# A change to a kernel

A Trainium2 kernel in raw Bass. Each change is traced through the code before it is run; then its result is given, and at the end why.

## The inputs

From the reference program:

~~~python
D_MODEL = 1024
BATCH = 1
SEQ = 256
DEPTH = 2
PLE_DIM = 256
NORM_EPS = 1e-6
MASK_VALUE = -1e30
SWA_Q_HEADS = 8
SWA_KV_HEADS = 2
SWA_HEAD_DIM = 64
SWA_WINDOW = 128
ROT_DIM = SWA_HEAD_DIM // 4
ROPE_THETA = 500000.0
GLA_HEADS = 4
GLA_DK = 64
GLA_DV = 128
GLA_GATE_RANK = 16
GLA_GATE_NORM = 16.0
GLA_CHUNK = 64
GDN_HEADS = 4
GDN_DK = 128
GDN_DV = 128
GDN_CONV = 4
GDN_CHUNK = 64
N_BRANCH = 3
N_GROUPS = 4
EXPERTS_PER_GROUP = 8
N_EXPERTS = N_GROUPS * EXPERTS_PER_GROUP
EXPERT_FF = 512
TOP_K = 2
MOE_BLOCK = 128
SWA_Q = SWA_Q_HEADS * SWA_HEAD_DIM
SWA_KV = SWA_KV_HEADS * SWA_HEAD_DIM
GLA_K = GLA_HEADS * GLA_DK
GLA_V = GLA_HEADS * GLA_DV
GDN_K = GDN_HEADS * GDN_DK
GDN_V = GDN_HEADS * GDN_DV
GDN_QKV = 2 * GDN_K + GDN_V
IN_SPLITS = (SWA_Q, SWA_KV, SWA_KV,
             GLA_K, GLA_K, GLA_V, GLA_GATE_RANK, GLA_V,
             GDN_QKV, GDN_HEADS, GDN_HEADS, GDN_V,
             N_BRANCH * D_MODEL)
IN_DIM = sum(IN_SPLITS)
~~~

The reference program's inputs, by name, type and shape:

~~~text
x: float32 [1, 256, 1024]
p: float32 [2, 1, 256, 256]
positions: int32 [1, 256]
attn_norm: float32 [2, 1024]
w_in: float32 [2, 1024, 7448]
q_norm: float32 [2, 64]
k_norm: float32 [2, 64]
sinks: float32 [2, 8]
gla_wa2: float32 [2, 16, 256]
gla_ba: float32 [2, 256]
gla_norm: float32 [2, 128]
gdn_conv: float32 [2, 4, 1536]
gdn_a_log: float32 [2, 4]
gdn_dt_bias: float32 [2, 4]
gdn_norm: float32 [2, 128]
w_br_a: float32 [2, 512, 1024]
w_br_b: float32 [2, 512, 1024]
w_br_c: float32 [2, 512, 1024]
w_o: float32 [2, 1024, 1024]
ffn_norm: float32 [2, 1024]
w_coarse: float32 [2, 1024, 4]
b_coarse: float32 [2, 4]
w_fine: float32 [2, 1024, 32]
b_fine: float32 [2, 32]
w_gate_e: float32 [2, 32, 1024, 512]
w_up_e: float32 [2, 32, 1024, 512]
w_down_e: float32 [2, 32, 512, 1024]
ple_norm: float32 [2, 1024]
w_ple_gate: float32 [2, 1024, 1024]
w_ple: float32 [2, 256, 1024]
~~~

## The kernel

This version passes the check below. Parts that the changes do not touch are left out, as marked.

~~~python
from contextlib import ExitStack
import numpy as np
import concourse.bass as bass
from concourse import mybir
F32 = mybir.dt.float32
I32 = mybir.dt.int32
ALU = mybir.AluOpType
ACT = mybir.ActivationFunctionType
AX = mybir.AxisListType
P = 128
D = 1024
SEQ = 256
T = SEQ // P
KT = D // P
EPS = 1e-6
BIG = 1e30
HEADS_A, KV_A, HD_A = 8, 2, 64
QK_A = (HEADS_A + KV_A) * HD_A
ROT = HD_A // 4
HALF = ROT // 2
H = 4
DK_B = 64
CHUNK = 64
RANK = 16
E = 32
GROUPS = 4
PER_GROUP = E // GROUPS
PAIRS = E // 2
FF = 512
FT = FF // P
CAP = 64
ROUNDS_MAX = 32
ROUNDS_LIMIT = PAIRS + 2 * SEQ // (CAP + 1)
PLE = 256
SLOT = 8 * 520
C_AQ, C_AK, C_BQ, C_BK, C_BV, C_LR, C_BR = 0, 512, 768, 1024, 1280, 1792, 1808
C_CQKV, C_BETA, C_CG, C_GATE = 2320, 3856, 3864, 4376
STATIC = [
# ... lines 39 to 48 left out
 J_GA0, J_WA, J_GA1, J_WO0, J_WO1, J_ROUTER, J_PG0, J_PG1, J_PLE) = range(24)
BEFORE_MOE = J_ROUTER + 1
NS = len(STATIC)
# ... lines 52 to 54 left out
LEVELS = 6
def _tables():
    t = {}
    t["ident"] = _s == _c
    t["causal"] = (_s <= _c) & _same
    t["after"] = (_s > _c) & _same
    t["chunk0"] = np.broadcast_to(_s < CHUNK, (P, P))
    t["chunk1"] = np.broadcast_to(_s >= CHUNK, (P, P))
    t["not_causal_big"] = np.where((_s <= _c) & _same, 0.0, BIG)
    for l in range(LEVELS):
        b = 1 << l
        t[f"level{l}"] = (_s // (2 * b) == _c // (2 * b)) & (_s // b % 2 == 0) & (_c // b % 2 == 1)
    t["ones"] = np.ones((P, P))
    t["before"] = _s < _c
    t["swa0"] = np.where(_c <= _s, 0.0, -BIG)
    k = np.arange(2 * P)[None, :]
    t["swa1"] = np.where((k > _s) & (k <= _s + P), 0.0, -BIG)
    t["pair_diag"] = (_s // DK_B) == (k // P)
    t["iota64"] = np.broadcast_to(np.arange(CAP), (P, CAP))
    t["iota32"] = np.broadcast_to(np.arange(ROUNDS_MAX), (P, ROUNDS_MAX))
    t["desc32"] = np.broadcast_to(E - np.arange(E), (P, E))
    t["desc4"] = np.broadcast_to(GROUPS - np.arange(GROUPS), (P, GROUPS))
    inv = (1.0 / (np.float32(500000.0) ** (np.arange(0, ROT, 2, dtype=np.float32) / np.float32(ROT))))
    t["inv_freq"] = np.broadcast_to(inv.astype(np.float32), (P, HALF))
    t["eps"] = np.full((P, 1), EPS)
    t["eps4"] = np.full((P, 1), 4 * EPS)
    t["one"] = np.ones((P, 1))
    at, off, parts = {}, 0, []
    for name, a in t.items():
        at[name] = (off, a.shape[1])
        off += a.shape[1]
        parts.append(np.asarray(a, np.float32))
    return at, np.concatenate(parts, 1)
TABLE_AT, TABLES = _tables()
ROWS = {"qk_gain": QK_A, "gla_norm": 128, "gdn_norm": 128, "sinks": HEADS_A, "dt_bias": H, "a_log": H,
        "b_router": 36}
ROW_AT, _o = {}, 0
for _n, _w in ROWS.items():
    ROW_AT[_n] = (_o, _w)
    _o += _w
ROW_N = _o
COLS = {"attn_norm": KT, "ffn_norm": KT, "ple_norm": KT, "conv": 48}
# ... lines 97 to 100 left out
COL_N = _o
class Signal:
    def __init__(self, sem, per):
        self.sem, self.per = sem, per
    def at(self, layer, k):
        return layer * self.per + k
def build(nc, a):
    with ExitStack() as ctx:
        _build(nc, a, ctx)
def _build(nc, a, ctx):
    L_N = a["x_layers"]
    def sb(name, shape, dt=F32):
        return ctx.enter_context(nc.sbuf_tensor(name, shape, dt))
    def signal(name, per=1):
        return Signal(ctx.enter_context(nc.semaphore(name)), per)
# ... lines 116 to 125 left out
    posi = sb("posi", [P, T], I32)
    small = sb("small", [P, 512])
    big_a = sb("big_a", [P, 14848])
    ps = ctx.enter_context(nc.psum_tensor("ps", [P, 8, 512], F32))
    class Arena:
        def __init__(self, ap):
            self.ap, self.off, self.size = ap, 0, ap.shape[1]
        def take(self, *dims, at=None):
            n = int(np.prod(dims))
            off = self.off if at is None else at
            if at is None:
                self.off += n
            assert off + n <= self.size, (off + n, self.size)
            v = self.ap[:, off:off + n]
            if len(dims) == 2:
                return v.rearrange("p (a b) -> p a b", a=dims[0])
            if len(dims) == 3:
                return v.rearrange("p (a b c) -> p a b c", a=dims[0], b=dims[1])
            return v
    A = Arena(big_a[:, :])
    scratch = Arena(ring[:, 3:6, :].rearrange("p s n -> p (s n)"))
    def table(name):
        o, n = TABLE_AT[name]
        return tab[:, o:o + n]
    def row(name):
        o, n = ROW_AT[name]
        return rows[:, o:o + n]
    def col(name):
        o, n = COL_AT[name]
        return cols[:, o:o + n]
    ident = table("ident")
    causal, after = table("causal"), table("after")
# ... lines 158 to 169 left out
    kg = scratch.take(T, 512)
    kd = scratch.take(T, 512)
    decT = scratch.take(T, 4, P)
    AT = scratch.take(T, 4, P)
    lower = scratch.take(T, 4, P)
    X = scratch.take(T, 4, P)
    XT = scratch.take(T, 4, P)
    Pm = scratch.take(T, 4, P)
    attG = scratch.take(T, 4, P)
    vnew = scratch.take(T, 512)
# ... lines 180 to 186 left out
    def in_h(i):
        return h_flat[:, 512 * i:512 * (i + 1)].rearrange("p (t n) -> p t n", t=T)
# ... lines 189 to 204 left out
    M = Arena(big_a[:, :])
# ... lines 206 to 237 left out
    def sm(*dims):
        n = int(np.prod(dims))
        v = small[:, so[0]:so[0] + n]
        so[0] += n
        assert so[0] <= 512
        if len(dims) == 2:
            return v.rearrange("p (a b) -> p a b", a=dims[0])
        if len(dims) == 3:
            return v.rearrange("p (a b c) -> p a b c", a=dims[0], b=dims[1])
        return v
# ... lines 248 to 252 left out
    beta = sm(T, H)
# ... lines 254 to 256 left out
    expG = sm(T, 4, H)
    negG = sm(T, H)
    betaG = sm(T, H)
# ... lines 260 to 263 left out
    den = sm(T, HEADS_A)
    esink = sm(T, HEADS_A)
    ra = [sm(T, 10, HALF) for _ in range(1)][0]
    so2 = sb("rope_tmp", [P, 3, T, 10, HALF])
    sso = sm(T, H)
    gmx = sm(T)
    m1 = sm(T)
# ... lines 271 to 275 left out
    pk = sm(T)
    s_tab = signal("tables_loaded")
    s_x0 = signal("x_loaded")
    s_par = signal("params_loaded", 3)
    s_par_used = signal("params_used")
    s_pin = signal("ple_input_loaded")
    s_slot = [signal(f"slot{i}_loaded") for i in range(6)]
    s_static_used = signal("static_chunk_used", NS)
# ... lines 284 to 309 left out
    s_trc_p = signal("c_transposed", 4)
    s_trc = signal("c_transposed_taken", 4)
    s_qd = signal("q_decayed")
# ... lines 313 to 322 left out
    s_wu_p = signal("w_u_products", T)
    s_wu = signal("w_u_ready", T)
    s_ws = signal("w_state", 3)
    s_vn = signal("v_new_ready", 4)
# ... lines 327 to 337 left out
    s_mg = signal("merge_added", 12)
# ... lines 339 to 363 left out
    s_mT = signal("merged_taken", 4)
# ... lines 365 to 395 left out
    def plan(eng, L, at, lo, hi):
        return eng.value_load(tbl[0:1, bass.ds(L * 64 + at, 1)], min_val=lo, max_val=hi)
    block = ctx.enter_context(nc.Block())
    def slot_view(j):
        name, c0, n = STATIC[j]
        kt = {"w_br_a": 4, "w_br_b": 4, "w_br_c": 4, "w_ple": 2}.get(name, KT)
        return ring[:, j % 3, 0:kt * n].rearrange("p (k n) -> p k n", k=kt)
    def chunk_used(L, j):
        return L * NS + 3 + j + 1
    def slot_loaded(L, j):
        return 16 * (L * (NS // 3 + PAIRS) + j // 3 + 1 + (PAIRS if j >= BEFORE_MOE else 0))
    def pair_loaded(L, c, pair):
        if c < 3:
            return 16 * (L * (NS // 3 + PAIRS) + BEFORE_MOE // 3 + pair + 1)
        return 16 * (L * PAIRS + pair + 1)
    @block.sync
    def _(sp):
        sp.dma_start(tab[:, :], a["tables"]).then_inc(s_tab.sem, 16)
        sp.dma_start(posi[:, :], a["positions"].rearrange("(t p) -> p t", p=P),
                     allow_slow_non_contiguous=True).then_inc(s_tab.sem, 16)
        sp.dma_start(x[:, :, :], a["x"].rearrange("(t p) d -> p t d", p=P)).then_inc(s_x0.sem, 16)
        moe = {"w_gate_e": a["w_gate_e"].rearrange("l e (p k) n -> (l e) p (k n)", k=KT),
               "w_up_e": a["w_up_e"].rearrange("l e (p k) n -> (l e) p (k n)", k=KT),
               "w_down_e": a["w_down_e"].rearrange("l e (p k) n -> (l e) p (k n)", k=FT)}
        def one(ap, i):
            return ap[bass.ds(i, 1)]
        with sp.Fori(0, L_N) as L:
            sp.wait_ge(s_par_used.sem, s_par_used.at(L, 1))
            sp.dma_start(cols[:, :], one(a["cols"], L).rearrange("l p n -> (l p) n")).then_inc(s_par.sem, 16)
            sp.dma_start(rows[:, :], one(a["rows"], L).rearrange("l n -> (l n)").partition_broadcast(P)
                         ).then_inc(s_par.sem, 16)
            sp.dma_start(wa2[:, :], one(a["wa2"], L).rearrange("l k n -> (l k) n")).then_inc(s_par.sem, 16)
            def load_static(j):
                name, c0, n = STATIC[j]
                kt = slot_view(j).shape[1]
                src = one(a[name], L)[:, :, c0:c0 + n].rearrange("l (p k) n -> (l p) k n", k=kt)
                sp.dma_start(slot_view(j), src).then_inc(s_slot[j % 3].sem, 16)
            for j in range(BEFORE_MOE):
                if j != J_AQ:
                    sp.wait_ge(s_static_used.sem, chunk_used(L, j - 2 if j == J_BK else j - 3))
                load_static(j)
            def load_pair(i, c):
                name = ("w_gate_e", "w_up_e", "w_down_e")[c // 2]
                src = one(moe[name], L * E + 2 * i + c % 2).rearrange("l p n -> (l p) n")
                sp.dma_start(ring[:, c, 0:4096], src).then_inc(s_slot[c].sem, 16)
            for c in range(3):
                sp.wait_ge(s_static_used.sem, chunk_used(L, BEFORE_MOE + c - 3))
                load_pair(0, c)
            sp.wait_ge(s_mT.sem, s_mT.at(L, 4))
            for c in range(3, 6):
                load_pair(0, c)
            sp.wait_ge(s_tbl.sem, L + 1)
            total = plan(sp, L, ROUNDS_MAX + PAIRS - 1, 1, 4096)
            with sp.Fori(1, PAIRS) as i:
                done = plan(sp, L, ROUNDS_MAX - 1 + i, 1, 4096)
                for s, c in ((s_gate, 0), (s_gate, 1), (s_up, 2), (s_up, 3), (s_down, 4), (s_down, 5)):
                    if c % 2 == 0:
                        sp.wait_ge(s.sem, done)
                    load_pair(i, c)
            sp.wait_ge(s_gate.sem, total)
            load_static(J_PG0)
            load_static(J_PG1)
            sp.wait_ge(s_up.sem, total)
            load_static(J_PLE)
        for t in range(T):
            sp.wait_ge(s_pg.sem, 4 * L_N + (3 if t == 0 else 4))
            sp.dma_start(a["out"].rearrange("(t p) d -> p t d", p=P)[:, t, :], x[:, t, :]).then_inc(s_out.sem, 16)
        sp.wait_ge(s_out.sem, 16 * T)
    @block.gpsimd
    def _(pool):
        pool.memset(blrT[:, :], 1.0).then_inc(s_zero.sem, 1)
        with pool.Fori(0, L_N) as L:
            for l in range(LEVELS):
                for t in range(T):
                    if l == 0:
                        pool.wait_ge(s_A.sem, s_A.at(L, t + 1))
                    else:
                        pool.wait_ge(s_P_p.sem, s_P_p.at(L, 2 * (l - 1) + t + 1))
                    pool.tensor_tensor(lower[:, t], AT[:, t],
                                       table(f"level{l}").unsqueeze(1).broadcast_to([P, 4, P]),
                                       ALU.mult).then_inc(s_lv.sem, 1)
            pool.wait_ge(s_wo.sem, s_wo.at(L, 1))
            pool.dma_start(pin, a["p"][bass.ds(L, 1)].rearrange("l (t p) n -> p (l t) n", p=P)
                           ).then_inc(s_pin.sem, 16)
            pool.memset(ye, 0.0)
            pool.memset(selwT, 0.0).then_inc(s_init.sem, 1)
    @block.tensor
    def _(pe):
        mm = nc.tensor.matmul
        tr = nc.tensor.transpose
        for c in range(3):
            pe.sem_inc(s_static_used.sem, 1)
        pe.sem_inc(s_swT_p.sem, 1)
        pe.wait_ge(s_tab.sem, 32)
        with pe.Fori(0, L_N) as L:
            def transpose_h(n):
                for t in range(T):
                    pe.wait_ge(s_h.sem, s_h.at(L, n * T + t + 1))
                    for q in range(2):
                        for k in range(4):
                            last = tr(ps[:, 4 + 2 * t + q, k * P:(k + 1) * P], h[:, t, 4 * q + k:D:KT], ident)
                        last.then_inc(s_hTp.sem, 1)
            def token_major(j, t, bank, c0, n, at=0):
                w = slot_view(j)
                for k in range(w.shape[1]):
                    last = mm(ps[:, bank, at:at + n], hT[:, k, t * P:(t + 1) * P], w[:, k, c0:c0 + n],
                              start=(k == 0), stop=(k == w.shape[1] - 1))
                return last
            def need(j):
                pe.wait_ge(s_slot[j % 3].sem, slot_loaded(L, j))
            transpose_h(0)
            pe.wait_ge(s_hT.sem, s_hT.at(L, 4))
            def channel_group(g):
                need(J_CQ + g)
                w = slot_view(J_CQ + g)
                if g == 2:
                    pe.wait_ge(s_conv_y.sem, s_conv_y.at(L, 1))
                for m in range(4):
                    b = (0 if g % 2 == 0 else 6) + m // 2
                    for k in range(KT):
                        last = mm(ps[:, b, (m % 2) * SEQ:(m % 2 + 1) * SEQ], w[:, k, m * P:(m + 1) * P],
                                  hT[:, k, :], start=(k == 0), stop=(k == KT - 1))
                last.then_inc(s_static_used.sem, 1)
            def conv_transposes(g):
                pe.wait_ge(s_conv_s.sem, s_conv_s.at(L, g + 1))
                if g:
                    pe.wait_ge(s_ct.sem, s_ct.at(L, g))
                for t in range(T):
                    for m in range(4):
                        last = tr(ps[:, 2 + t, m * P:(m + 1) * P], conv_y[:, m, t * P:(t + 1) * P], ident)
                last.then_inc(s_ct_p.sem, 1)
# ... lines 527 to 564 left out
            def c_transposes(i, src, b, ready):
                ready()
                for t in range(T):
                    for hh in range(H):
                        last = tr(ps[:, b + t, hh * P:(hh + 1) * P], src[:, t, hh * P:(hh + 1) * P], ident)
                last.then_inc(s_trc_p.sem, 1)
            def k_ready():
                pe.wait_ge(s_kqn.sem, L + 1)
                pe.wait_ge(s_pj_act.sem, s_pj_act.at(L, 1))
                pe.wait_ge(s_G.sem, s_G.at(L, 2))
# ... lines 575 to 580 left out
            def kb_ready():
                pe.wait_ge(s_kb.sem, L + 1)
                pe.wait_ge(s_pj_dve.sem, s_pj_dve.at(L, 2))
            c_transposes(1, tmpk, 4, kb_ready)
            def q_ready():
                pe.wait_ge(s_trc.sem, s_trc.at(L, 1))
# ... lines 587 to 600 left out
            def qd_ready():
                pe.wait_ge(s_qd.sem, L + 1)
            c_transposes(3, ct[:, :, 0:512], 6, qd_ready)
            units = [(J_BK, 0), (J_BK, 1), (J_AQ, 0), (J_AQ, 1)]
            def unit(i):
                j, t = units[i]
                if t == 0:
                    need(j)
                    pe.wait_ge(s_pj_act.sem, s_pj_act.at(L, 2 + i // 2))
                last = token_major(j, t, t, 0, 512)
                if t == 1:
                    last.then_inc(s_static_used.sem, 1)
# ... lines 613 to 644 left out
            for t in range(T):
# ... lines 646 to 649 left out
                for hh in range(H):
                    last = mm(ps[:, 4 + t, hh * P:(hh + 1) * P], XT[:, t, hh, :],
                              ct[:, t, 1024 + hh * P:1024 + (hh + 1) * P], start=True, stop=True)
                last.then_inc(s_wu_p.sem, 1)
            def scan(n):
                t, r = n // 2, CHUNK * (n % 2)
                if n:
                    pe.wait_ge(s_S.sem, s_S.at(L, n))
                    m = CHUNK if r == 0 else P
                    for hh in range(H):
                        last = mm(ps[0:m, 6, hh * P:(hh + 1) * P], wT[:, hh, t * P:t * P + m], Sc[:, hh, :],
                                  start=True, stop=True)
                    last.then_inc(s_ws.sem, 1)
                if n == 0:
                    pe.wait_ge(s_wu.sem, s_wu.at(L, 2))
                if n:
                    for hh in range(H):
                        mm(ps[r:r + CHUNK, 2 + t, hh * P:(hh + 1) * P], qdT_c[:, hh, t * P + r:t * P + r + CHUNK],
                           Sc[:, hh, :], start=(hh == 0), stop=(hh == H - 1), skip_group_check=True)
                pe.wait_ge(s_vn.sem, s_vn.at(L, n + 1))
                if n < 3:
                    for hh in range(H):
                        last = mm(ps[:, 7, hh * P:(hh + 1) * P], kd[r:r + CHUNK, t, hh * P:(hh + 1) * P],
                                  vnew[r:r + CHUNK, t, hh * P:(hh + 1) * P], start=True, stop=True)
                    last.then_inc(s_ds.sem, 1)
                if r:
                    for half in range(2):
                        o = CHUNK * half
                        for hh in range(H):
                            last = mm(ps[o:o + CHUNK, 2 + t, hh * P:(hh + 1) * P], attG[:, t, hh, o:o + CHUNK],
                                      vnew[:, t, hh * P:(hh + 1) * P],
                                      start=(t == 0 and half == 0 and hh == 0), stop=(hh == H - 1), skip_group_check=True)
                    last.then_inc(s_oc.sem, 1)
            def gla_state_product(n):
                t, r = n // 2, CHUNK * (n % 2)
                b = 1 - n % 2
                if n == 2:
                    pe.wait_ge(s_Sb.sem, s_Sb.at(L, 1))
                for g in range(2):
                    last = mm(ps[:, b, g * 256:(g + 1) * 256], kdb[r:r + CHUNK, t, g * P:(g + 1) * P],
                              bt[r:r + CHUNK, t, 512 + g * 256:512 + (g + 1) * 256], start=True, stop=True)
                last.then_inc(s_du_p.sem, 1)
            scan(0)
            pe.wait_ge(s_lar.sem, L + 1)
            for t in range(T):
                mm(ps[:, 0, t * 256:(t + 1) * 256], causal, la[:, t, :], start=True, stop=True)
            for t in range(T):
# ... lines 697 to 725 left out
            for t in range(T):
# ... lines 727 to 740 left out
                last.then_inc(s_oc.sem, 1)
            def y_transposes(n):
                pe.wait_ge(s_y.sem, s_y.at(L, n + 1))
                for t in range(T):
                    for k in range(4):
                        last = tr(ps[:, 6 + t, k * P:(k + 1) * P], y_of[n][:, t, k:512:4], ident)
                last.then_inc(s_yT_p.sem, 1)
            def merge_gates(n, jg):
                need(jg)
                for t in range(T):
                    if n:
                        pe.wait_ge(s_mg.sem, s_mg.at(L, 4 * n + t - 1))
                    last = token_major(jg, t, t, 0, 512)
                last.then_inc(s_static_used.sem, 1)
            def branch_product(t, f, jg):
                w = slot_view(jg + 1)
                for k in range(4):
                    last = mm(ps[:, 2 + t, :], yT[:, k, t * P:(t + 1) * P], w[:, k, f * 512:(f + 1) * 512],
                              start=(k == 0), stop=(k == 3))
                return last
            def merge_first(n, jg):
                need(jg + 1)
                pe.wait_ge(s_yT.sem, s_yT.at(L, n + 1))
                for t in range(T):
                    branch_product(t, 0, jg).then_inc(s_gt_p.sem, 1)
            def merge_second(n, jg):
                need(jg + 2)
                pe.wait_ge(s_mg.sem, s_mg.at(L, 4 * n + 1))
                token_major(jg + 2, 0, 0, 0, 512)
                branch_product(0, 1, jg).then_inc(s_gt_p.sem, 1)
                pe.wait_ge(s_mg.sem, s_mg.at(L, 4 * n + 2))
                branch_product(1, 1, jg).then_inc(s_static_used.sem, 1)
                token_major(jg + 2, 1, 1, 0, 512).then_inc(s_static_used.sem, 1)
            merge_gates(0, J_GC0)
            y_transposes(0)
            merge_first(0, J_GC0)
            merge_second(0, J_GC0)
# ... lines 778 to 782 left out
                tr(ps[:, 6, t * P:(t + 1) * P], aq[:, t, 512:640], ident)
                last = tr(ps[:, 6, 256 + t * P:256 + (t + 1) * P], kswap[:, t, :], ident)
            last.then_inc(s_tra_p.sem, 1)
            merge_gates(1, J_GB0)
            def score(hh, t, out):
                r = HD_A * (hh % 2)
                kv = hh // (HEADS_A // KV_A)
                keys = (kTa if kv == hh % 2 else kTb)[r:r + HD_A, 0:P * (t + 1)]
                return mm(out, qT_a[r:r + HD_A, hh // 2, t * P:(t + 1) * P], keys, start=True, stop=True)
            pe.wait_ge(s_tra.sem, L + 1)
            for hh in range(HEADS_A):
                last = score(hh, 0, ps[:, 4 + hh % 2, (hh // 2) * P:(hh // 2 + 1) * P])
            last.then_inc(s_sc_p.sem, 1)
            y_transposes(1)
            merge_first(1, J_GB0)
            pe.wait_ge(s_sc.sem, s_sc.at(L, 1))
            for hh in range(HEADS_A):
                b = (6, 4)[hh % 2] + hh // 4
                last = score(hh, 1, ps[:, b, (hh // 2 % 2) * SEQ:(hh // 2 % 2 + 1) * SEQ])
            last.then_inc(s_sc_p.sem, 1)
            merge_second(1, J_GB0)
            merge_gates(2, J_GA0)
            pe.wait_ge(s_pe.sem, L + 1)
            for i in range(6):
                if i >= 4:
# ... lines 808 to 818 left out
                                  start=(kb == 0), stop=(kb == t))
                last.then_inc(s_pv.sem, 1)
            y_transposes(2)
            merge_first(2, J_GA0)
            merge_second(2, J_GA0)
            pe.wait_ge(s_mg.sem, s_mg.at(L, 12))
            for t in range(T):
                for q in range(2):
                    for k in range(4):
                        last = tr(ps[:, 4 + 2 * t + q, k * P:(k + 1) * P], merged[:, t, 4 * q + k:D:KT], ident)
                    last.then_inc(s_mT_p.sem, 1)
            pe.wait_ge(s_mT.sem, s_mT.at(L, 4))
            for f in range(2):
                need(J_WO0 + f)
                for t in range(T):
                    token_major(J_WO0 + f, t, 2 * f + t, 0, 512).then_inc((s_wo, s_static_used)[t].sem, 1)
            transpose_h(1)
            pe.wait_ge(s_hT.sem, s_hT.at(L, 8))
            need(J_ROUTER)
            for t in range(T):
                last = token_major(J_ROUTER, t, 6, 0, 36, at=64 * t)
            last.then_inc(s_static_used.sem, 1)
            pe.wait_ge(s_init.sem, L + 1)
            for t in range(T):
# ... lines 843 to 849 left out
            mm(ps[:, 7, 2 * E:3 * E], table("ones"), chosen[:, 0, :], start=True, stop=False)
            mm(ps[:, 7, 2 * E:3 * E], table("ones"), chosen[:, 1, :], start=False, stop=True).then_inc(s_pos_p.sem, 1)
            def gather():
                for k in range(KT):
                    for t in range(T):
                        last = mm(ps[:, 4 + k // 4, (k % 4) * P:(k % 4 + 1) * P], h[:, t, k:D:KT],
                                  sel[:, t].rearrange("p j s -> p (j s)"), start=(t == 0), stop=(t == T - 1))
                last.then_inc(s_ga.sem, 1)
            def scatter():
                for t in range(T):
                    for f in range(2):
                        last = mm(ps[:, 2 * t + f, :], selwT[:, t * P:(t + 1) * P], ye[:, f * 512:(f + 1) * 512],
                                  start=False, stop=False, skip_group_check=True)
                return last
# ... lines 864 to 919 left out
            for f in range(2):
                need(J_PG0 + f)
                for t in range(T):
# ... lines 923 to 927 left out
                    if t == 1:
                        last.then_inc(s_static_used.sem, 1)
                    for k in range(2):
                        last = mm(ps[:, b + 1, :], pinT[:, k, t * P:(t + 1) * P], w[:, k, f * 512:(f + 1) * 512],
                                  start=(k == 0), stop=(k == 1))
                    last.then_inc((s_pg_p if i < 3 else s_static_used).sem, 1)
    @block.scalar
    def _(act):
        def fn(*args, **kw):
            return nc.scalar.activation(*args, **kw)
        eps, one = table("eps"), table("one")
        def table_of(function):
            fn(warm[:, 0:1], one, function)
        act.wait_ge(s_trig.sem, 1)
        fn(cossin[:, :, :, :], cossin[:, :, :, :], ACT.Sin).then_inc(s_trigd.sem, 1)
        act.sem_inc(s_swT.sem, 1)
        act.sem_inc(s_hg.sem, 1)
        act.sem_inc(s_ye.sem, 1)
        act.wait_ge(s_x0.sem, 16)
        with act.Fori(0, L_N) as L:
            def rms_of_x(n):
                for t in range(T):
                    if n == 0:
                        act.wait_ge(s_pg.sem, 4 * L + 3 + t)
                    else:
                        act.wait_ge(s_x.sem, s_x.at(L, (n - 1) * T + t + 1))
                    fn(h[:, t, :], x[:, t, :], ACT.Square, accum_out=ss[:, t:t + 1])
                    act.drain()
                    fn(rms[:, t:t + 1], ss[:, t:t + 1], ACT.Sqrt, scale=1.0 / D, bias=eps).then_inc(s_ss.sem, 1)
            rms_of_x(0)
            table_of(ACT.Tanh)
            act.wait_ge(s_par.sem, 48 * (L + 1))
            fn(nea, row("a_log"), ACT.Exp)
            for g in range(3):
                act.wait_ge(s_conv_y.sem, s_conv_y.at(L, g + 1))
                fn(conv_e, conv_y, ACT.Tanh, scale=0.5).then_inc(s_conv_e.sem, 1)
                if g == 2:
                    act.wait_ge(s_static_used.sem, chunk_used(L, J_CG))
                    fn(ba.rearrange("p t n -> p (t n)"), ps[:, 6, 0:16], ACT.Copy).then_inc(s_beta_e.sem, 1)
                    fn(cg, ps[:, 4:6, :], ACT.Tanh, scale=0.5).then_inc(s_gexp.sem, 1)
# ... lines 968 to 970 left out
                fn(ct[:, :, g * 512:(g + 1) * 512], ps[:, 2:4, :], ACT.Copy, scale=0.5
                   ).then_inc(s_ct.sem, 1)
            act.wait_ge(s_static_used.sem, chunk_used(L, J_BVT))
            act.wait_ge(s_zero.sem, 1)
            fn(blrT[0:RANK, :], ps[0:RANK, 7, 0:SEQ], ACT.Copy)
# ... lines 976 to 980 left out
            act.wait_ge(s_nsq.sem, L + 1)
            fn(ssq, ssq, ACT.Sqrt, bias=eps).then_inc(s_nr.sem, 1)
            act.wait_ge(s_G_p.sem, L + 1)
            fn(expG.rearrange("p t a h -> p (t a h)"), ps[:, 6, 64:96], ACT.Exp).then_inc(s_G.sem, 1)
            fn(negG, ps[:, 6, 64:96].rearrange("p (t a) -> p t a", t=T)[:, :, 0:4], ACT.Copy, scale=-1.0
               ).then_inc(s_G.sem, 1)
            act.wait_ge(s_static_used.sem, chunk_used(L, J_BR))
            fn(br, ps[:, 4:6, :], ACT.Tanh, scale=0.5).then_inc(s_gexp.sem, 1)
            def take_c(i, dst, b):
                act.wait_ge(s_trc_p.sem, s_trc_p.at(L, i + 1))
                for t in range(T):
                    last = fn(dst[:, :, t * P:(t + 1) * P], ps[:, b + t, :].rearrange("p (h n) -> p h n", h=H),
                              ACT.Copy)
                last.then_inc(s_trc.sem, 1)
            take_c(0, kT_c, 6)
            act.drain()
            for t in range(T):
                act.wait_ge(s_dm.sem, s_dm.at(L, t + 1))
                for hh in range(H):
                    last = fn(decT[:, t, hh, :], decT[:, t, hh, :], ACT.Exp, bias=negG[:, t, hh:hh + 1])
                last.then_inc(s_dec.sem, 1)
            act.wait_ge(s_static_used.sem, chunk_used(L, J_AKV))
            fn(aq[:, :, 512:768], ps[:, 0:2, 0:256], ACT.Copy)
            fn(bt[:, :, 0:256], ps[:, 0:2, 256:512], ACT.Copy).then_inc(s_pj_act.sem, 1)
# ... lines 1005 to 1007 left out
            for l in range(LEVELS):
# ... lines 1009 to 1013 left out
                if l in (1, 3):
                    act.wait_ge(s_static_used.sem, chunk_used(L, J_BK + l // 2))
                    if l == 1:
                        last = fn(bt[:, :, 256:768], ps[:, 0:2, :], ACT.Copy)
# ... lines 1018 to 1024 left out
            for t in range(T):
                act.wait_ge(s_wu_p.sem, s_wu_p.at(L, t + 1))
                act.wait_ge(s_trc.sem, s_trc.at(L, 4))
                fn(wT[:, :, t * P:(t + 1) * P], ps[:, 2 + t, :].rearrange("p (h n) -> p h n", h=H), ACT.Copy)
                fn(u[:, t, :], ps[:, 4 + t, :], ACT.Copy).then_inc(s_wu.sem, 1)
            act.wait_ge(s_b_p.sem, L + 1)
            fn(eb.rearrange("p t n -> p (t n)"), ps[:, 0, :], ACT.Exp)
            fn(enb.rearrange("p t n -> p (t n)"), ps[:, 0, :], ACT.Exp, scale=-1.0)
# ... lines 1033 to 1037 left out
            def o_norm(n):
                act.wait_ge(s_on.sem, s_on.at(L, n + 1))
                fn(sso, sso, ACT.Sqrt, scale=4.0 / P, bias=table("eps4")).then_inc(s_onr.sem, 1)
            table_of(ACT.Sqrt)
            o_norm(0)
            o_norm(1)
            act.wait_ge(s_asq.sem, L + 1)
            fn(ssa, ssa, ACT.Sqrt, scale=1.0 / HD_A, bias=eps).then_inc(s_ar.sem, 1)
            def take_yT(n):
                act.wait_ge(s_yT_p.sem, s_yT_p.at(L, n + 1))
                for t in range(T):
                    last = fn(yT[:, :, t * P:(t + 1) * P], ps[:, 6 + t, :].rearrange("p (k n) -> p k n", k=4), ACT.Copy)
                last.then_inc(s_yT.sem, 1)
            def gate(i):
                if i % 4 < 3:
                    act.wait_ge(s_gt_p.sem, s_gt_p.at(L, 3 * (i // 4) + i % 4 + 1))
                else:
                    act.wait_ge(s_static_used.sem, chunk_used(L, J_GC1 + 3 * (i // 4)))
                if i >= 2:
                    act.wait_ge(s_mg.sem, s_mg.at(L, i - 1))
                fn(tmpA[:, i % 2, :], ps[:, i % 2, :], ACT.Tanh, scale=0.5).then_inc(s_gt_e.sem, 1)
            table_of(ACT.Tanh)
# ... lines 1060 to 1117 left out
            for i in range(4):
                if i < 3:
                    act.wait_ge(s_pg_p.sem, s_pg_p.at(L, i + 1))
                else:
                    act.wait_ge(s_static_used.sem, chunk_used(L, J_PLE))
                fn(gtmp[:, i % 2, :], ps[:, 2 * (i % 2), :], ACT.Tanh, scale=0.5).then_inc(s_pg_e.sem, 1)
            table_of(ACT.Sqrt)
    @block.vector
    def _(dve):
        v = nc.vector
        tt, ts, stt = v.tensor_tensor, v.tensor_scalar, v.scalar_tensor_tensor
        def over(ap, shape):
            return ap.broadcast_to(shape)
        dve.sem_inc(s_par_used.sem, 1)
        for _i in range(4):
            dve.sem_inc(s_pg.sem, 1)
        dve.wait_ge(s_tab.sem, 32)
        trig = so2[:, :, :, :, :].rearrange("p a t h n -> p (a t h n)")
        n_trig = 2 * T * HALF
        posf, kf2, ang2 = trig[:, 0:T], trig[:, 16:16 + n_trig], trig[:, 64:64 + n_trig]
        kf = kf2.rearrange("p (w t n) -> p w t n", w=2, t=T)
        ang = ang2.rearrange("p (w t n) -> p w t n", w=2, t=T)
        v.tensor_copy(posf, posi[:, :])
        dve.drain()
        for w in range(2):
            tt(ang[:, w], over(posf.unsqueeze(2), [P, T, HALF]), over(table("inv_freq").unsqueeze(1), [P, T, HALF]),
               ALU.mult)
        dve.drain()
        for w in range(2):
# ... lines 1147 to 1160 left out
        dve.drain()
        ts(cossin[:, :, :, :], ang, 3.1415925, -3.1415925, ALU.min, ALU.max).then_inc(s_trig.sem, 1)
        v.memset(base_f[:, :], 0.0)
        dve.wait_ge(s_x0.sem, 16)
        dve.wait_ge(s_trigd.sem, 1)
        with dve.Fori(0, L_N) as L:
            def normed(n, t):
                dve.wait_ge(s_ss.sem, s_ss.at(L, n * T + t + 1))
                v.reciprocal(rstd[:, t:t + 1], rms[:, t:t + 1])
                dve.drain()
                ts(h[:, t, :], x[:, t, :], rstd[:, t:t + 1], None, ALU.mult).then_inc(s_h.sem, 1)
            def take_hT(n, gain):
                if n == 0:
                    dve.wait_ge(s_par.sem, 48 * (L + 1))
                for q in range(4):
                    t, half = divmod(q, 2)
                    dve.wait_ge(s_hTp.sem, s_hTp.at(L, 4 * n + q + 1))
                    tt(hT[:, 4 * half:4 * half + 4, t * P:(t + 1) * P],
                       ps[:, 4 + q, :].rearrange("p (k n) -> p k n", k=4),
                       over(col(gain)[:, 4 * half:4 * half + 4].unsqueeze(2), [P, 4, P]), ALU.mult
                       ).then_inc(s_hT.sem, 1)
            def twice_gated(out, half_tanh, gated):
                return stt(out=out, in0=half_tanh, scalar=1.0, in1=gated, op0=ALU.add, op1=ALU.mult)
# ... lines 1184 to 1187 left out
            def conv(g):
                b = 0 if g % 2 == 0 else 6
                dve.wait_ge(s_static_used.sem, chunk_used(L, J_CQ + g))
                if g:
                    dve.wait_ge(s_ct_p.sem, s_ct_p.at(L, g))
# ... lines 1193 to 1224 left out
            def heads(ap):
                return ap.rearrange("p t (h n) -> p t h n", n=P)
# ... lines 1227 to 1239 left out
            qc, kc, vc = ct[:, :, 0:512], ct[:, :, 512:1024], ct[:, :, 1024:1536]
            def by_head(out, in0, scale, **kw):
                return tt(heads(out), heads(in0), over(scale.unsqueeze(3), [P, T, H, P]), ALU.mult)
            by_head(kc, kc, ssq[:, :, 4:8])
            by_head(qc, qc, ssq[:, :, 0:4]).then_inc(s_kqn.sem, 1)
            dve.drain()
            by_head(tmpk, kc, beta).then_inc(s_kb.sem, 1)
            by_head(vc, vc, beta)
            dve.wait_ge(s_gexp.sem, s_gexp.at(L, 2))
            twice_gated(br, br, ps[:, 4:6, :]).then_inc(s_pj_dve.sem, 1)
            dve.wait_ge(s_G.sem, s_G.at(L, 2))
            tt(betaG, beta, expG[:, :, 0, :], ALU.mult)
            dve.drain()
            by_head(kg, kc, betaG)
            by_head(kd, kc, expG[:, :, 1, :])
            for t in range(T):
                dve.wait_ge(s_Gr_p.sem, s_Gr_p.at(L, t + 1))
                tt(decT[:, t], ps[:, 2 + t, :].rearrange("p (h n) -> p h n", h=H),
                   over(table("not_causal_big").unsqueeze(1), [P, 4, P]), ALU.subtract).then_inc(s_dm.sem, 1)
            for t in range(T):
                dve.wait_ge(s_dec.sem, s_dec.at(L, t + 1))
                dve.wait_ge(s_A_p.sem, s_A_p.at(L, t + 1))
                tt(AT[:, t], ps[:, 2 + t, :].rearrange("p (h n) -> p h n", h=H), decT[:, t], ALU.mult
                   ).then_inc(s_A.sem, 1)
            for t in range(T):
                dve.wait_ge(s_at_p.sem, s_at_p.at(L, t + 1))
                tt(attG[:, t], ps[:, 4 + t, :].rearrange("p (h n) -> p h n", h=H), decT[:, t], ALU.mult
                   ).then_inc(s_at.sem, 1)
            dve.wait_ge(s_trc_p.sem, s_trc_p.at(L, 3))
            by_head(qc, qc, expG[:, :, 0, :]).then_inc(s_qd.sem, 1)
            for l in range(LEVELS):
                for t in range(T):
                    dve.wait_ge(s_D_p.sem, s_D_p.at(L, 2 * l + t + 1))
# ... lines 1273 to 1276 left out
                    tt(XT[:, t], XT[:, t] if l else idb, ps[:, 4 + t, :].rearrange("p (h n) -> p h n", h=H),
                       ALU.subtract).then_inc(s_X.sem, 1)
                dve.drain()
            def scan_v(n):
                t, r = n // 2, CHUNK * (n % 2)
                rs = slice(r, r + CHUNK)
                if n == 0:
                    dve.wait_ge(s_wu.sem, s_wu.at(L, 2))
                    v.tensor_copy(vnew[rs, t, :], u[rs, t, :]).then_inc(s_vn.sem, 1)
                else:
                    dve.wait_ge(s_ws.sem, s_ws.at(L, n))
                    tt(vnew[rs, t, :], u[rs, t, :], ps[rs, 6, :], ALU.subtract).then_inc(s_vn.sem, 1)
            def scan_S(n):
                t = n // 2
                dve.wait_ge(s_ds.sem, s_ds.at(L, n + 1))
                new = ps[:, 7, :].rearrange("p (h n) -> p h n", h=H)
                if n == 0:
                    v.tensor_copy(Sc, new).then_inc(s_S.sem, 1)
                else:
                    tt(Sc, Sc, over(expG[:, t, 2 + n % 2, :].unsqueeze(2), [P, H, P]), ALU.mult)
                    dve.drain()
                    tt(Sc, Sc, new, ALU.add).then_inc(s_S.sem, 1)
                dve.drain()
# ... lines 1300 to 1357 left out
            def merge(i):
                f, t = (i % 4) // 2, i % 2
                e = tmpA[:, t, :]
                dve.wait_ge(s_gt_e.sem, s_gt_e.at(L, i + 1))
                dst = merged[:, t, f * 512:(f + 1) * 512]
                if i < 4:
                    twice_gated(dst, e, ps[:, 2 + t, :]).then_inc(s_mg.sem, 1)
                else:
                    twice_gated(e, e, ps[:, 2 + t, :])
                    dve.drain()
                    tt(dst, dst, e, ALU.add).then_inc(s_mg.sem, 1)
# ... lines 1369 to 1462 left out
            def first_max(dst, vals, top, desc):
                for t in range(T):
                    stt(out=dst[:, t, :], in0=vals[:, t, :], scalar=top[:, t:t + 1], in1=desc, op0=ALU.is_equal,
                        op1=ALU.mult)
                dve.drain()
                v.tensor_reduce(pk, dst, AX.X, ALU.max)
                dve.drain()
                tt(dst, dst, over(pk.unsqueeze(2), [P, T, E]), ALU.is_equal)
                dve.drain()
# ... lines 1472 to 1503 left out
            def select(dst, pair, offset):
                for t in range(T):
                    last = stt(out=dst[:, t], in0=over(posm[:, t, bass.ds(pair * 2, 2)].unsqueeze(2), [P, 2, CAP]),
                               scalar=offset, in1=over(table("iota64").unsqueeze(1), [P, 2, CAP]),
                               op0=ALU.subtract, op1=ALU.is_equal)
                return last
# ... lines 1510 to 1548 left out
            def take_gathered():
                for half in range(2):
                    last = tt(xgT[:, 4 * half:4 * half + 4, :], ps[:, 4 + half, :].rearrange("p (k n) -> p k n", k=4),
                              over(col("ffn_norm")[:, 4 * half:4 * half + 4].unsqueeze(2), [P, 4, P]), ALU.mult)
                last.then_inc(s_xg.sem, 1)
# ... lines 1554 to 1605 left out
def kernel(**inputs):
# ... lines 1607 to 1609 left out
    L = i["w_in"].shape[0]
    def by_feature(g):
        return g.reshape(L, P, -1)
    conv = i["gdn_conv"].transpose(0, 2, 1).reshape(L, 12, P, 4).transpose(0, 2, 1, 3).reshape(L, P, 48)
    arrays = {
# ... lines 1615 to 1620 left out
        "rows": np.concatenate([np.tile(i["q_norm"], (1, HEADS_A)), np.tile(i["k_norm"], (1, KV_A)), i["gla_norm"],
# ... lines 1622 to 1632 left out
    for name, v in arrays.items():
        v = np.ascontiguousarray(v)
        feed[f"in_{name}"] = v
        a[name] = nc.dram_tensor(f"in_{name}", v.shape, mybir.dt.from_np(v.dtype), kind="ExternalInput").ap()
    a["out"] = nc.dram_tensor("out_x", (SEQ, D), F32, kind="ExternalOutput").ap()
# ... lines 1638 to 1641 left out
~~~

## The check

Each version is built for the chip and then run in the instruction-level simulator with its race detector on. The run must end, and the outputs must be finite and agree with the reference within bounds. A version can fail by a data race, a semaphore race, a deadlock, NaN or inf, wrong values, a read of memory that it has not written, or a refusal by the build. The simulator fills memory that was never written with NaN and refuses most reads of bytes that still belong to an earlier tile.

## Change 1, to the kernel above

~~~diff
--- before.py
+++ after.py
@@ -74,8 +74,6 @@
     t["iota32"] = np.broadcast_to(np.arange(ROUNDS_MAX), (P, ROUNDS_MAX))
     t["desc32"] = np.broadcast_to(E - np.arange(E), (P, E))
     t["desc4"] = np.broadcast_to(GROUPS - np.arange(GROUPS), (P, GROUPS))
-    inv = (1.0 / (np.float32(500000.0) ** (np.arange(0, ROT, 2, dtype=np.float32) / np.float32(ROT))))
-    t["inv_freq"] = np.broadcast_to(inv.astype(np.float32), (P, HALF))
     t["eps"] = np.full((P, 1), EPS)
     t["eps4"] = np.full((P, 1), 4 * EPS)
     t["one"] = np.ones((P, 1))
@@ -86,6 +84,7 @@
         parts.append(np.asarray(a, np.float32))
     return at, np.concatenate(parts, 1)
 TABLE_AT, TABLES = _tables()
+INV_FREQ = (1.0 / (np.float32(500000.0) ** (np.arange(0, ROT, 2, dtype=np.float32) / np.float32(ROT)))).astype(np.float32)
 ROWS = {"qk_gain": QK_A, "gla_norm": 128, "gdn_norm": 128, "sinks": HEADS_A, "dt_bias": H, "a_log": H,
         "b_router": 36}
 ROW_AT, _o = {}, 0
@@ -264,6 +263,7 @@
     den = sm(T, HEADS_A)
     esink = sm(T, HEADS_A)
     ra = [sm(T, 10, HALF) for _ in range(1)][0]
+    inv_freq = sb("inv_freq", [P, HALF])
     so2 = sb("rope_tmp", [P, 3, T, 10, HALF])
     sso = sm(T, H)
     gmx = sm(T)
@@ -276,6 +276,7 @@
     pk = sm(T)
     s_tab = signal("tables_loaded")
     s_x0 = signal("x_loaded")
+    s_posi = signal("positions_loaded")
     s_par = signal("params_loaded", 3)
     s_par_used = signal("params_used")
     s_pin = signal("ple_input_loaded")
@@ -410,10 +411,10 @@
         return 16 * (L * PAIRS + pair + 1)
     @block.sync
     def _(sp):
+        sp.dma_start(posi[:, :], a["positions"].rearrange("(t p) -> p t", p=P),
+                     allow_slow_non_contiguous=True).then_inc(s_posi.sem, 16)
+        sp.dma_start(x[:, :, :], a["x"].rearrange("(t p) d -> p t d", p=P)).then_inc(s_x0.sem, 16)
         sp.dma_start(tab[:, :], a["tables"]).then_inc(s_tab.sem, 16)
-        sp.dma_start(posi[:, :], a["positions"].rearrange("(t p) -> p t", p=P),
-                     allow_slow_non_contiguous=True).then_inc(s_tab.sem, 16)
-        sp.dma_start(x[:, :, :], a["x"].rearrange("(t p) d -> p t d", p=P)).then_inc(s_x0.sem, 16)
         moe = {"w_gate_e": a["w_gate_e"].rearrange("l e (p k) n -> (l e) p (k n)", k=KT),
                "w_up_e": a["w_up_e"].rearrange("l e (p k) n -> (l e) p (k n)", k=KT),
                "w_down_e": a["w_down_e"].rearrange("l e (p k) n -> (l e) p (k n)", k=FT)}
@@ -486,7 +487,7 @@
         for c in range(3):
             pe.sem_inc(s_static_used.sem, 1)
         pe.sem_inc(s_swT_p.sem, 1)
-        pe.wait_ge(s_tab.sem, 32)
+        pe.wait_ge(s_tab.sem, 16)
         with pe.Fori(0, L_N) as L:
             def transpose_h(n):
                 for t in range(T):
@@ -660,8 +661,6 @@
                         last = mm(ps[0:m, 6, hh * P:(hh + 1) * P], wT[:, hh, t * P:t * P + m], Sc[:, hh, :],
                                   start=True, stop=True)
                     last.then_inc(s_ws.sem, 1)
-                if n == 0:
-                    pe.wait_ge(s_wu.sem, s_wu.at(L, 2))
                 if n:
                     for hh in range(H):
                         mm(ps[r:r + CHUNK, 2 + t, hh * P:(hh + 1) * P], qdT_c[:, hh, t * P + r:t * P + r + CHUNK],
@@ -690,6 +689,7 @@
                               bt[r:r + CHUNK, t, 512 + g * 256:512 + (g + 1) * 256], start=True, stop=True)
                 last.then_inc(s_du_p.sem, 1)
             scan(0)
+            pe.wait_ge(s_wu.sem, s_wu.at(L, 2))
             pe.wait_ge(s_lar.sem, L + 1)
             for t in range(T):
                 mm(ps[:, 0, t * 256:(t + 1) * 256], causal, la[:, t, :], start=True, stop=True)
@@ -745,13 +745,14 @@
                     for k in range(4):
                         last = tr(ps[:, 6 + t, k * P:(k + 1) * P], y_of[n][:, t, k:512:4], ident)
                 last.then_inc(s_yT_p.sem, 1)
-            def merge_gates(n, jg):
-                need(jg)
-                for t in range(T):
-                    if n:
-                        pe.wait_ge(s_mg.sem, s_mg.at(L, 4 * n + t - 1))
-                    last = token_major(jg, t, t, 0, 512)
-                last.then_inc(s_static_used.sem, 1)
+            def merge_gate(n, jg, t):
+                if t == 0:
+                    need(jg)
+                if n:
+                    pe.wait_ge(s_mg.sem, s_mg.at(L, 4 * n + t - 1))
+                last = token_major(jg, t, t, 0, 512)
+                if t == T - 1:
+                    last.then_inc(s_static_used.sem, 1)
             def branch_product(t, f, jg):
                 w = slot_view(jg + 1)
                 for k in range(4):
@@ -771,7 +772,8 @@
                 pe.wait_ge(s_mg.sem, s_mg.at(L, 4 * n + 2))
                 branch_product(1, 1, jg).then_inc(s_static_used.sem, 1)
                 token_major(jg + 2, 1, 1, 0, 512).then_inc(s_static_used.sem, 1)
-            merge_gates(0, J_GC0)
+            merge_gate(0, J_GC0, 0)
+            merge_gate(0, J_GC0, 1)
             y_transposes(0)
             merge_first(0, J_GC0)
             merge_second(0, J_GC0)
@@ -783,17 +785,18 @@
                 tr(ps[:, 6, t * P:(t + 1) * P], aq[:, t, 512:640], ident)
                 last = tr(ps[:, 6, 256 + t * P:256 + (t + 1) * P], kswap[:, t, :], ident)
             last.then_inc(s_tra_p.sem, 1)
-            merge_gates(1, J_GB0)
+            merge_gate(1, J_GB0, 0)
+            merge_gate(1, J_GB0, 1)
             def score(hh, t, out):
                 r = HD_A * (hh % 2)
                 kv = hh // (HEADS_A // KV_A)
                 keys = (kTa if kv == hh % 2 else kTb)[r:r + HD_A, 0:P * (t + 1)]
                 return mm(out, qT_a[r:r + HD_A, hh // 2, t * P:(t + 1) * P], keys, start=True, stop=True)
             pe.wait_ge(s_tra.sem, L + 1)
+            y_transposes(1)
             for hh in range(HEADS_A):
                 last = score(hh, 0, ps[:, 4 + hh % 2, (hh // 2) * P:(hh // 2 + 1) * P])
             last.then_inc(s_sc_p.sem, 1)
-            y_transposes(1)
             merge_first(1, J_GB0)
             pe.wait_ge(s_sc.sem, s_sc.at(L, 1))
             for hh in range(HEADS_A):
@@ -801,7 +804,7 @@
                 last = score(hh, 1, ps[:, b, (hh // 2 % 2) * SEQ:(hh // 2 % 2 + 1) * SEQ])
             last.then_inc(s_sc_p.sem, 1)
             merge_second(1, J_GB0)
-            merge_gates(2, J_GA0)
+            merge_gate(2, J_GA0, 0)
             pe.wait_ge(s_pe.sem, L + 1)
             for i in range(6):
                 if i >= 4:
@@ -819,18 +822,20 @@
                                   start=(kb == 0), stop=(kb == t))
                 last.then_inc(s_pv.sem, 1)
             y_transposes(2)
+            merge_gate(2, J_GA0, 1)
             merge_first(2, J_GA0)
             merge_second(2, J_GA0)
-            pe.wait_ge(s_mg.sem, s_mg.at(L, 12))
-            for t in range(T):
+            for t in range(T):
+                pe.wait_ge(s_mg.sem, s_mg.at(L, 11 + t))
                 for q in range(2):
                     for k in range(4):
                         last = tr(ps[:, 4 + 2 * t + q, k * P:(k + 1) * P], merged[:, t, 4 * q + k:D:KT], ident)
                     last.then_inc(s_mT_p.sem, 1)
-            pe.wait_ge(s_mT.sem, s_mT.at(L, 4))
             for f in range(2):
                 need(J_WO0 + f)
                 for t in range(T):
+                    if f == 0:
+                        pe.wait_ge(s_mT.sem, s_mT.at(L, 2 * t + 2))
                     token_major(J_WO0 + f, t, 2 * f + t, 0, 512).then_inc((s_wo, s_static_used)[t].sem, 1)
             transpose_h(1)
             pe.wait_ge(s_hT.sem, s_hT.at(L, 8))
@@ -943,6 +948,7 @@
         act.sem_inc(s_swT.sem, 1)
         act.sem_inc(s_hg.sem, 1)
         act.sem_inc(s_ye.sem, 1)
+        act.wait_ge(s_tab.sem, 16)
         act.wait_ge(s_x0.sem, 16)
         with act.Fori(0, L_N) as L:
             def rms_of_x(n):
@@ -954,6 +960,7 @@
                     fn(h[:, t, :], x[:, t, :], ACT.Square, accum_out=ss[:, t:t + 1])
                     act.drain()
                     fn(rms[:, t:t + 1], ss[:, t:t + 1], ACT.Sqrt, scale=1.0 / D, bias=eps).then_inc(s_ss.sem, 1)
+            table_of(ACT.Sqrt)
             rms_of_x(0)
             table_of(ACT.Tanh)
             act.wait_ge(s_par.sem, 48 * (L + 1))
@@ -1026,6 +1033,8 @@
                 act.wait_ge(s_wu_p.sem, s_wu_p.at(L, t + 1))
                 act.wait_ge(s_trc.sem, s_trc.at(L, 4))
                 fn(wT[:, :, t * P:(t + 1) * P], ps[:, 2 + t, :].rearrange("p (h n) -> p h n", h=H), ACT.Copy)
+                if t == 0:
+                    act.wait_ge(s_vn.sem, s_vn.at(L, 1))
                 fn(u[:, t, :], ps[:, 4 + t, :], ACT.Copy).then_inc(s_wu.sem, 1)
             act.wait_ge(s_b_p.sem, L + 1)
             fn(eb.rearrange("p t n -> p (t n)"), ps[:, 0, :], ACT.Exp)
@@ -1121,7 +1130,6 @@
                 else:
                     act.wait_ge(s_static_used.sem, chunk_used(L, J_PLE))
                 fn(gtmp[:, i % 2, :], ps[:, 2 * (i % 2), :], ACT.Tanh, scale=0.5).then_inc(s_pg_e.sem, 1)
-            table_of(ACT.Sqrt)
     @block.vector
     def _(dve):
         v = nc.vector
@@ -1131,7 +1139,9 @@
         dve.sem_inc(s_par_used.sem, 1)
         for _i in range(4):
             dve.sem_inc(s_pg.sem, 1)
-        dve.wait_ge(s_tab.sem, 32)
+        for n in range(HALF):
+            v.memset(inv_freq[:, n:n + 1], float(INV_FREQ[n]))
+        dve.wait_ge(s_posi.sem, 16)
         trig = so2[:, :, :, :, :].rearrange("p a t h n -> p (a t h n)")
         n_trig = 2 * T * HALF
         posf, kf2, ang2 = trig[:, 0:T], trig[:, 16:16 + n_trig], trig[:, 64:64 + n_trig]
@@ -1140,7 +1150,7 @@
         v.tensor_copy(posf, posi[:, :])
         dve.drain()
         for w in range(2):
-            tt(ang[:, w], over(posf.unsqueeze(2), [P, T, HALF]), over(table("inv_freq").unsqueeze(1), [P, T, HALF]),
+            tt(ang[:, w], over(posf.unsqueeze(2), [P, T, HALF]), over(inv_freq[:, :].unsqueeze(1), [P, T, HALF]),
                ALU.mult)
         dve.drain()
         for w in range(2):
@@ -1163,6 +1173,7 @@
         v.memset(base_f[:, :], 0.0)
         dve.wait_ge(s_x0.sem, 16)
         dve.wait_ge(s_trigd.sem, 1)
+        dve.wait_ge(s_tab.sem, 16)
         with dve.Fori(0, L_N) as L:
             def normed(n, t):
                 dve.wait_ge(s_ss.sem, s_ss.at(L, n * T + t + 1))
@@ -1248,25 +1259,25 @@
             dve.wait_ge(s_gexp.sem, s_gexp.at(L, 2))
             twice_gated(br, br, ps[:, 4:6, :]).then_inc(s_pj_dve.sem, 1)
             dve.wait_ge(s_G.sem, s_G.at(L, 2))
-            tt(betaG, beta, expG[:, :, 0, :], ALU.mult)
-            dve.drain()
-            by_head(kg, kc, betaG)
-            by_head(kd, kc, expG[:, :, 1, :])
             for t in range(T):
                 dve.wait_ge(s_Gr_p.sem, s_Gr_p.at(L, t + 1))
                 tt(decT[:, t], ps[:, 2 + t, :].rearrange("p (h n) -> p h n", h=H),
                    over(table("not_causal_big").unsqueeze(1), [P, 4, P]), ALU.subtract).then_inc(s_dm.sem, 1)
+            tt(betaG, beta, expG[:, :, 0, :], ALU.mult)
+            dve.drain()
+            by_head(kg, kc, betaG)
+            by_head(kd, kc, expG[:, :, 1, :])
             for t in range(T):
                 dve.wait_ge(s_dec.sem, s_dec.at(L, t + 1))
                 dve.wait_ge(s_A_p.sem, s_A_p.at(L, t + 1))
                 tt(AT[:, t], ps[:, 2 + t, :].rearrange("p (h n) -> p h n", h=H), decT[:, t], ALU.mult
                    ).then_inc(s_A.sem, 1)
+            dve.wait_ge(s_trc_p.sem, s_trc_p.at(L, 3))
+            by_head(qc, qc, expG[:, :, 0, :]).then_inc(s_qd.sem, 1)
             for t in range(T):
                 dve.wait_ge(s_at_p.sem, s_at_p.at(L, t + 1))
                 tt(attG[:, t], ps[:, 4 + t, :].rearrange("p (h n) -> p h n", h=H), decT[:, t], ALU.mult
                    ).then_inc(s_at.sem, 1)
-            dve.wait_ge(s_trc_p.sem, s_trc_p.at(L, 3))
-            by_head(qc, qc, expG[:, :, 0, :]).then_inc(s_qd.sem, 1)
             for l in range(LEVELS):
                 for t in range(T):
                     dve.wait_ge(s_D_p.sem, s_D_p.at(L, 2 * l + t + 1))
@@ -1281,8 +1292,8 @@
                 t, r = n // 2, CHUNK * (n % 2)
                 rs = slice(r, r + CHUNK)
                 if n == 0:
-                    dve.wait_ge(s_wu.sem, s_wu.at(L, 2))
-                    v.tensor_copy(vnew[rs, t, :], u[rs, t, :]).then_inc(s_vn.sem, 1)
+                    dve.wait_ge(s_wu_p.sem, s_wu_p.at(L, 1))
+                    v.tensor_copy(vnew[rs, t, :], ps[rs, 4, :]).then_inc(s_vn.sem, 1)
                 else:
                     dve.wait_ge(s_ws.sem, s_ws.at(L, n))
                     tt(vnew[rs, t, :], u[rs, t, :], ps[rs, 6, :], ALU.subtract).then_inc(s_vn.sem, 1)
~~~

### Trace

1. The hunks, in order.
- `inv_freq` leaves `TABLES`; host constant `INV_FREQ`, SBUF tensor `inv_freq` [128, 8] and semaphore `s_posi` are added.
- SP: loads become posi (`s_posi`), x (`s_x0`), tab (`s_tab`, total now 16).
- PE: `s_tab` wait 32 → 16; the `s_wu` ≥ 2 wait moves from inside `scan(0)` to after it.
- PE: `merge_gates` is split per t; `y_transposes(1)` (banks 6, 7) moves before the t=0 scores (banks 4, 5); `merge_gate(2, J_GA0, 1)` (bank 1) moves after `y_transposes(2)`.
- PE: `s_mg` and `s_mT` waits become per t (banks 4-7, then 0-3).
- ACT: new `s_tab` wait; `table_of(ACT.Sqrt)` moves to the loop top; `s_vn` wait before the `u` copy at t=0 (bank 4).
- DVE: memsets of `inv_freq`, waits on `s_posi` and `s_tab`; `betaG`/`kg`/`kd` move after `decT`; the `qc` decay moves before `attG`; `scan_v(0)` reads `ps[rs, 4, :]`.

2. Start-up. The eight memsets cover columns 0..7 of `inv_freq`, and `dve.drain()` after the `posf` copy precedes the read. Each of the three loads has its own semaphore, and each wait is for the full 16. PE, ACT and DVE wait on `s_tab` before their loops. Pool reads `level` tables after `s_A`, which DVE raises inside its loop. `table_of` reads `one` after ACT's new wait. The shown trig lines read no table; lines 1147-1160 are left out.

3. Does `scan_v(0)` with ACT's `s_vn` wait form a cycle? PE's t=0 products end with `then_inc(s_wu_p)` → 1. DVE waits `s_wu_p` ≥ 1, copies bank 4 rows 0:64 into `vnew`, and raises `s_vn` to 1. ACT copies `wT` from bank 2, waits `s_vn` ≥ 1, then reads bank 4, so the two readers of bank 4 are serial. DVE's copy needs only PE. `s_vn` has per=4 and still gets four increments per layer, so L=1 waits for 5. No cycle here.

4. What did the moved `s_wu` wait cover in `scan(0)`? With n=0, r=0, `scan(0)` waits `s_vn` ≥ 1, then writes bank 7 from `kd` and `vnew`.
- `kd`: DVE writes it earlier, with a drain per level before `scan_v(0)`.
- Bank 7's last shown reader is ACT's copy of the `qd` transposes (`c_transposes(3, ..., 6, ...)`). That copy precedes ACT's level loop, which feeds the level chain producing `XT`, hence `s_wu_p` and `s_vn`. The chain's waits sit in left-out lines.
- Bank 0 writes and `scan(1)`'s reads of `wT` come after the re-placed wait.
- `scan_v(1)` reads `u[64:128, 0]` after `s_ws`, which PE raises after `s_wu` ≥ 2.

5. The `betaG`/`kg`/`kd` move. They still follow the `s_G` ≥ 2 wait, and the drain still separates `betaG` from `kg`. PE uses them after the level loop's `s_X` increments and drains. `decT` is read in `AT` after `s_dec`. Closed by those lines.

6. The `qc` decay before `attG`. Could `s_trc_p` ≥ 3 depend on later DVE work? The third increment comes from transpose 2 under `q_ready`, which waits on `s_trc` ≥ 1 from ACT's `take_c(0)`. `s_at` follows products that use the transposed q, so it cannot precede that transpose. The overwrite of `qc` stays behind its PE reader.

7. Did `s_qd` also order PE behind `attG`? Before, `s_qd` rose after DVE read banks 4, 5. Now PE passes `qd_ready` earlier. `c_transposes(3)` writes banks 6, 7, which `attG` does not read, and `unit` writes banks 0, 1. The next writes to banks 4, 5 are the level products that raise `s_D_p`. `s_at` is raised per t by DVE and exists for a waiter; that waiter and the level waits lie in lines 587-644, left out. The printed lines show no conflict, and the point stays unproven.

8. `y_transposes(1)` moved up. It writes banks 6, 7 after `pe.wait_ge(s_tra.sem, L + 1)`, which covers the copy out of bank 6. `take_yT(0)` finished before `merge_first(0)`. The t=0 scores write banks 4, 5 only. The deadlock question is whether `s_y` ≥ 2 needs `s_sc_p` ≥ 1. `y_of[1]` depends on `o_norm(1)`, which ACT issues before any merge-phase work. The DVE call order is in left-out lines, so a score consumer standing before that increment cannot be excluded. The t=1 scores into banks 6, 7 still follow `merge_first(1)`'s `s_yT` ≥ 2.

9. `merge_gate(2, J_GA0, 1)` moved down. For n=2, t=0 waits `s_mg` ≥ 7 (merge(6), after gate(6) read bank 0); t=1 waits `s_mg` ≥ 8 (bank 1 freed).
- ACT's gate(9) waits `s_gt_p` ≥ 8, raised in `merge_first(2)` after the moved matmuls; the Trainium skill, TensorE page, states matmuls complete in program order.
- The `s_static_used` increment keeps its rank: no shown increment lies between the old and new positions. SP's load of chunk `J_GA0 + 3` = `J_WO0` is merely later and is first needed after `merge_second(2)`.
- The attention work in lines 808-818 now runs without `s_mg` ≥ 8. merge(7) reads bank 3, gate(7) reads bank 1. If those lines write bank 1 or 3, only `s_pe` and the left-out waits order it. If they write bank 1, the moved matmul follows `s_y` ≥ 3, which follows the attention output. The banks are not printed.

10. `s_mg` ≥ 11 + t. merge(i) writes t = i % 2, f = (i % 4) // 2, and raises `s_mg` to i+1. The last writes to `merged[:, 0]` are i=8, 10, so 11 suffices; for t=1 they are i=9, 11, so 12. Meanwhile gate(11) reads bank 1 and merge(11) reads bank 3, while PE writes banks 4, 5. No bank is shared.

11. `s_mT` ≥ 2t + 2. `s_mT_p` rises in the order (t0,q0), (t0,q1), (t1,q0), (t1,q1). For t=0, `token_major` reads `hT[:, 0..7, 0:128]`, complete at 2, and writes bank 0 while the copies read banks 6, 7. For t=1 it needs 4. PE has passed `s_mg` ≥ 12 by then, so banks 0-3 are free. f=1 follows both waits. Pool's `s_wo` wait now passes with `s_mT` ≥ 2; merges and merged transposes are complete by then, and the placement of `pin`, `ye`, `selwT` is not printed.

12. Weighing. No printed line gives a certain fault. Possible ones, in order of meeting: PE writes to banks 4, 5 against `attG` (step 7), a cycle on `s_y` (step 8), and attention banks against merge(7) (step 9); all depend on left-out lines. The riskiest visible new access is DVE's read of bank 4 beside ACT's, closed by `act.wait_ge(s_vn.sem, s_vn.at(L, 1))`. The forecast is a pass, with a data race the likeliest alternative.

Verdict before the run: it passes the check (chance of passing: 57 in 100).

### Result

The version passed the check.

## Why change 1 passed

A near version failed with a data race:

~~~text
PsumBankConflict: PSUM bank conflict (core 0): Activation READ(ps) and the earlier DVE READ(ps) both use PSUM bank 4, partitions 0-31, and nothing orders them: the earlier instruction is DVE instruction #133 and engine Activation is only synchronized with DVE instructions through #132.
Prior Instruction I-2581 : DVE TensorCopy wait:S[w_u_products]>=R[DVE_tmp_2456] out=[dt.float32@ring_set+22720:[[24960, 64], [1, 512]]] in=[dt.float32@ps_set+2048:[[4096, 64], [1, 512]]]  update:S[v_new_ready]++1
[cut]
~~~

From that version to this one:

~~~diff
--- before.py
+++ after.py
@@ -1034,4 +1034,6 @@
                 act.wait_ge(s_trc.sem, s_trc.at(L, 4))
                 fn(wT[:, :, t * P:(t + 1) * P], ps[:, 2 + t, :].rearrange("p (h n) -> p h n", h=H), ACT.Copy)
+                if t == 0:
+                    act.wait_ge(s_vn.sem, s_vn.at(L, 1))
                 fn(u[:, t, :], ps[:, 4 + t, :], ACT.Copy).then_inc(s_wu.sem, 1)
             act.wait_ge(s_b_p.sem, L + 1)
~~~

The tightest place is PSUM bank 4. After the change `scan_v(0)` no longer waits for `s_wu`. It waits on `s_wu_p` ≥ 1 and copies `ps[rs, 4, :]`, partitions 0-63, into `vnew`. ACT's t=0 trip is released by the same `s_wu_p` value and reads `ps[:, 4 + t, :]`, bank 4 on all partitions, into `u`. So two engines read one bank × quadrant after one PE increment.

`act.wait_ge(s_vn.sem, s_vn.at(L, 1))` makes them serial, because DVE's copy carries `then_inc(s_vn.sem, 1)`. That copy needs only PE's t=0 products, so no cycle forms. In the original kernel only ACT read that bank here, and DVE read `u` in SBUF after `s_wu` ≥ 2.

The near version lacks that wait. Its message names DVE TensorCopy I-2581, waiting on `w_u_products` and updating `v_new_ready`. It reads `ps_set+2048` (2048 / 512 = bank 4) over 64 partitions. The cut message does not print the Activation read. By the code it is the `u` copy at t=0: it reads bank 4 on the same `s_wu_p` value, and the added wait, the only difference, stands directly before it.

The rule comes from the Trainium skill, PSUM page, and agrees with the message: two engines on one bank × quadrant at once collide, reads against reads included, and readers can get wrong data. Neither version was run on the chip.

The trace in hindsight. The forecast was right. One statement in step 4 has no printed support: it calls ACT's copy of the `qd` transposes a shown reader of bank 7 and places it before ACT's level loop, but that copy is in left-out lines, and the last printed reader of bank 7 before `scan(0)` is `take_c(0, kT_c, 6)`. Step 3 decided it: both readers of bank 4 were found and closed with ACT's `s_vn` wait. Recounted: `s_vn` at L=1 waits 1·4+1 = 5; `s_mg` 7 and 8; gate(9) waits 3·2+1+1 = 8; `s_mg` 11 and 12; `s_mT` 2 and 4.

Steps 4, 7, 8, 9 and 11 rested partly on left-out lines. The pass settles them for the simulator only: no conflict on banks 4, 5 against `attG`, no cycle on `s_y`, and no clash of the attention banks with merge(7).

To carry over. When a change moves a VectorE read from an SBUF copy to the PSUM bank that ScalarE also evacuates, find the semaphore that orders the two reads. Both waiting on the same matmul increment does not order them, and read against read in one bank × quadrant collides.
